# A change to a kernel

A Trainium2 kernel in raw Bass. Each change is traced through the code before it is run; then its result is given, and at the end why.

## The inputs

From the reference program:

~~~python
D_MODEL = 1024
BATCH = 1
SEQ = 1024
DEPTH = 1
DEC_BATCH = 8
DEC_SEQ = 1
PAST_LEN = 8192
PAGE_SIZE = 128
RWKV_HEAD_DIM = 64
RWKV_HEADS = D_MODEL // RWKV_HEAD_DIM
RWKV_WIDTH = RWKV_HEADS * RWKV_HEAD_DIM
LORA_DECAY = max(32, int(round(1.8 * D_MODEL ** 0.5 / 32)) * 32)
LORA_ICLR = max(32, int(round(1.8 * D_MODEL ** 0.5 / 32)) * 32)
LORA_VRES = max(32, int(round(1.3 * D_MODEL ** 0.5 / 32)) * 32)
RWKV_GN_EPS = 64e-5
GLA_HEADS = 4
GLA_KEY_WIDTH = D_MODEL // 2
GLA_VAL_WIDTH = D_MODEL
GLA_DK = GLA_KEY_WIDTH // GLA_HEADS
GLA_DV = GLA_VAL_WIDTH // GLA_HEADS
GLA_GATE_RANK = 16
GLA_GATE_NORMALIZER = 16.0
GLA_CHUNK = 64
GLA_NORM_EPS = 1e-5
FFN_HIDDEN = ((((8 * D_MODEL + 2) // 3) + 255) // 256) * 256
NORM_EPS = 1e-6
SHIFT_SIZES = (RWKV_WIDTH, RWKV_WIDTH, RWKV_WIDTH, LORA_DECAY, LORA_ICLR)
REST_SIZES = (GLA_KEY_WIDTH, GLA_KEY_WIDTH, GLA_VAL_WIDTH, GLA_GATE_RANK, D_MODEL, D_MODEL)
N_SHIFT = sum(SHIFT_SIZES)
def setup_inputs(seed: int = 0) -> dict:
    key = jax.random.key(seed)
    ks = iter(jax.random.split(key, 40))
    f32 = jnp.float32
    def nrm(shape, scale):
        return jax.random.normal(next(ks), shape, f32) * scale
    def unif(shape, lo, hi):
        return jax.random.uniform(next(ks), shape, f32, lo, hi)
    L, Lv, D = DEPTH, DEPTH - 1, D_MODEL
    return {
        'x_prompt': nrm((BATCH, SEQ, D), 1.0),
        'x_sample': nrm((DEC_BATCH, DEC_SEQ, D), 1.0),
        'state_shift': nrm((L, DEC_BATCH, D), 1.0),
        'state_wkv': nrm((L, DEC_BATCH, RWKV_HEADS, RWKV_HEAD_DIM, RWKV_HEAD_DIM), 0.05),
        'state_gla': nrm((L, DEC_BATCH, GLA_HEADS, GLA_DK, GLA_DV), 0.05),
        'norm_mix': 1.0 + nrm((L, D), 0.05),
        'w_in': nrm((L, D, N_IN), D ** -0.5),
        'mu_shift': unif((L, N_SHIFT), 0.0, 1.0),
        'rwkv_w0': unif((L, RWKV_WIDTH), -6.0, -1.0),
        'rwkv_w2': nrm((L, LORA_DECAY, RWKV_WIDTH), 0.5 * LORA_DECAY ** -0.5),
        'rwkv_a0': nrm((L, RWKV_WIDTH), 0.1),
        'rwkv_a2': nrm((L, LORA_ICLR, RWKV_WIDTH), 0.5 * LORA_ICLR ** -0.5),
        'rwkv_k_k': 0.85 + nrm((L, RWKV_WIDTH), 0.05),
        'rwkv_k_a': 1.0 + nrm((L, RWKV_WIDTH), 0.05),
        'rwkv_r_k': nrm((L, RWKV_HEADS, RWKV_HEAD_DIM), 0.1),
        'rwkv_lnx_g': 1.0 + nrm((L, RWKV_WIDTH), 0.05),
        'rwkv_lnx_b': nrm((L, RWKV_WIDTH), 0.01),
        'vres_w1': nrm((Lv, D, LORA_VRES), D ** -0.5),
        'vres_mu': unif((Lv, LORA_VRES), 0.0, 1.0),
        'vres_w2': nrm((Lv, LORA_VRES, RWKV_WIDTH), 0.5 * LORA_VRES ** -0.5),
        'vres_v0': nrm((Lv, RWKV_WIDTH), 0.1),
        'gla_a2': nrm((L, GLA_GATE_RANK, GLA_KEY_WIDTH), GLA_GATE_RANK ** -0.5),
        'gla_ab': nrm((L, GLA_KEY_WIDTH), 0.01),
        'gla_norm_g': 1.0 + nrm((L, GLA_DV), 0.05),
        'w_o': nrm((L, D, D), D ** -0.5),
        'norm_ffn': 1.0 + nrm((L, D), 0.05),
        'ffn_w_gu': nrm((L, D, 2 * FFN_HIDDEN), D ** -0.5),
        'ffn_w_down': nrm((L, FFN_HIDDEN, D), FFN_HIDDEN ** -0.5),
        'norm_final': 1.0 + nrm((D,), 0.05),
    }
def setup_inputs(seed=0):
    import zlib
    import numpy as np
    out = dict(_drawn_inputs(seed))
    spreads = {}
    factors = {'rwkv_lnx_b': 8.0, 'gla_ab': 8.0}
    for name, (base, spread) in spreads.items():
        noise = np.random.default_rng([zlib.crc32(name.encode()), seed]).standard_normal(out[name].shape)
        drawn = base * np.exp(spread * noise) if base else spread * noise
        out[name] = jnp.asarray(drawn.astype(out[name].dtype))
    for name, factor in factors.items():
        out[name] = (out[name] * factor).astype(out[name].dtype)
    return out
~~~

## The kernel

This version passes the check below. Parts that the changes do not touch are left out, as marked.

~~~python
from contextlib import ExitStack
# ... lines 2 to 7 stand in the diff
AX_X = mybir.AxisListType.X
P = 128
D = 1024
KT = D // P
T = 1024
NS = 8
TS = T + NS
XC = T + 2 * NS
HD = 64
NP = D // P
# ... lines 18 to 22 left out
VT = DV // P
CG = 128
NG = T // CG
F = 2816
FT = F // P
# ... lines 28 to 34 left out
TB = [(0, 344), (344, 344), (688, 344)]
PB = [(0, 342), (342, 342), (684, 340)]
LEVELS = [2, 4, 8, 16, 32]
C_ONES, C_BONES, C_ID, C_IDS, C_NIDS = 0, 128, 256, 384, 448
# ... lines 39 to 44 left out
C_DELTA = C_CAUSAL + 128
C_EPS = C_DELTA + NS
NCONST = C_EPS + 3
# ... lines 48 to 51 left out
W_LORA = 4096
WP = 4224
G_Q, G_K, G_V, G_B = 0, 1024, 2048, 4096
WG = 6144
# ... lines 56 to 61 stand in the diff
            return ctx.enter_context(nc.semaphore(name))
        def at(off, *dims):
            n = 1
            for d in dims:
                n *= d
            assert off + n <= 53200
            v = arena[:, off:off + n]
            if len(dims) == 1:
                return v
            names = "abcd"[:len(dims)]
            return v.rearrange("p (" + " ".join(names) + ") -> p " + " ".join(names),
                               **{names[j]: dims[j] for j in range(1, len(dims))})
        XN = at(0, KT, XC)
        MG = at(8320, KT, TS)
        WB = at(16576, WG)
        PAR = at(22720, NP, NPAR)
# ... lines 78 to 82 left out
        SMALL = 23960
        CON = at(24832, NCONST)
        ONES = CON[:, C_ONES:C_ONES + 128]
        BONES = CON[:, C_BONES:C_BONES + 128]
        IDF = CON[:, C_ID:C_ID + 128]
# ... lines 88 to 95 stand in the diff
        N_WLO = at(A0 + 3096, KT, 128)
        N_T0 = at(A0 + 4120, 1 + XC)
        N_WGLO = at(A0 + 5168, KT, 16)
        o = A0
# ... lines 100 to 129 left out
        o = A0
# ... lines 131 to 140 left out
        PPB = [at(aofs + 1024 * j, 8, 2 * CR) for j in range(2)]
        KE = at(take(T), T)
        ldofs = take(TS)
        LD = at(ldofs, TS)
# ... lines 145 to 150 stand in the diff
        GTB = [at(epofs, 8, 2 * CR), at(16576 + WP, 8, 2 * CR)]
        RK = at(take(TS), TS)
        TG = at(take(TS), TS)
        O = at(take(T), T)
# ... lines 155 to 169 left out
        assert max(gla_end, pair_end) <= 53200, (gla_end, pair_end)
        Q_R, Q_KP, Q_V, Q_KK, Q_KA, Q_W = range(6)
        SV = at(SMALL, 6, NP, NS)
        SB = at(SMALL + 384, NP, NS)
        STG = at(SMALL + 448, NP, NS)
# ... lines 175 to 203 stand in the diff
        out_of = [sem(f"bank{b}_evacuated") for b in range(3)]
        sq_ready, sq_used, rs_ready, xn_ready = sem("sq_ready"), sem("sq_used"), sem("rs_ready"), sem("xn_ready")
        v_step = sem("vector_step")
# ... lines 207 to 245 left out
        merged = sem("pair_merged")
        pairs_over = sem("pairs_over")
# ... lines 248 to 267 left out
        st_loaded = sem("sample_state_loaded")
        sv_done = sem("sample_values_transposed")
        sv_ready = sem("sample_values_ready")
        pool_step = sem("gpsimd_step")
        sa_step = sem("sample_vector_step")
        so_ready, so_done = sem("sample_out_ready"), sem("sample_out_transposed")
        osq_ready = sem("sample_root_ready")
# ... lines 275 to 292 stand in the diff
        J_GLA, PER_GLA = 3, 6
        J_PAIR, PER_PAIR = J_GLA + GH * PER_GLA, 10
        J_WO = J_PAIR + NP * PER_PAIR
        J_N2 = J_WO + KT + 1
        J_FFN = J_N2
        J_DOWN = J_FFN + 2 * FT
        J_N3 = J_DOWN + KT + 1
# ... lines 300 to 304 left out
        ends = {(job, b): slot(m) for m, (job, b, kt, n) in enumerate(PRODUCTS) if kt == n - 1}
# ... lines 306 to 311 left out
        def _(sp):
# ... lines 313 to 319 left out
            sp.dma_start(GAINS, gains[:, :, :]).then_inc(par_loaded, 16)
            sp.dma_start(MULO[:, 0:1], mu_lo[:, :]).then_inc(par_loaded, 16)
            sp.dma_start(GPAR, glapar[:, :]).then_inc(par_loaded, 16)
            with sp.Fori(0, GH) as h:
                sp.wait_ge(done[2], h * PER_GLA + (J_GLA - 1))
                sp.dma_start(WB, w_gla[h, :, :]).then_inc(gw_loaded, 16)
                sp.dma_start(GA2[0:16, :], w_gla2[h, :, :]).then_inc(gw_loaded, 16)
            sp.wait_ge(done[2], J_PAIR - 1)
            sp.dma_start(WB[:, 0:WP], w_pair[0, :, :]).then_inc(pw, 16)
# ... lines 329 to 364 stand in the diff
            sp.wait_ge(g_stored, 32 * GH)
            sp.wait_ge(s_stored, 16 * NP)
            sp.wait_ge(shift_stored, 16)
            sp.wait_ge(stored, 16 * (1 + KT))
        @block.gpsimd
        def _(pool):
            pool.wait_ge(xn_ready, KT)
            pool.dma_start(shT[:, :, :], XN[:, :, T - 1:TS]).then_inc(shift_stored, 16)
            with pool.Fori(0, GH) as h:
# ... lines 374 to 387 left out
            nc.gpsimd.tensor_tensor(S1, QQ[:, Q_V, :].unsqueeze(2).to_broadcast([P, HD, HD]),
                                    QQ[:, Q_KP, :].unsqueeze(1).to_broadcast([P, HD, HD]), ALU.mult).then_inc(pool_step, 1)
        @block.tensor
        def _(pe):
            def mm(out, lhsT, rhs, start, stop):
                return nc.tensor.matmul(out, lhsT, rhs, start=start, stop=stop)
            def gate(s, value):
                pe.wait_ge(s, value)
                pe.nop(nofuse=True)
# ... lines 397 to 417 left out
            with pe.Fori(0, GH) as h:
# ... lines 419 to 421 left out
                for b, (c0, n) in enumerate(XT):
                    gate(out_of[b], j0)
                    mm(bank[b][:, 0:n], GA2[0:16, :], GLO[0:16, c0:c0 + n], True, True).then_inc(done[b], 1)
# ... lines 425 to 459 left out
                for c in range(NG):
                    gate(g_sp, h * (NG + 1) + (c + 1))
                    mm(bank[4][:, 0:DV], KTM[:, c, :], VTM[:, c, :], True, True).then_inc(g_sps, 1)
# ... lines 463 to 470 left out
                mm(bank[3][0:NS, 0:P], GK_[:, T:TS], IDF, True, True).then_inc(g_kst, 1)
# ... lines 472 to 511 left out
            def chunk_step(i, c, stage):
# ... lines 513 to 519 left out
                if stage == 1:
# ... lines 521 to 523 left out
                    mm(bank[4][:, 0:HD], YB[c // 8][:, c % 8, :], RH, True, True).then_inc(u_done, 1)
# ... lines 525 to 537 left out
            def head_sums(src, blocks, before):
                for b, (c0, n) in enumerate(blocks):
                    gate(out_of[b], before)
                    mm(bank[b][:, 0:n], BONES, src[:, c0:c0 + n], True, True).then_inc(done[b], 1)
# ... lines 542 to 550 left out
            def chunk_products(i, previous):
# ... lines 552 to 589 left out
                for lv in range(len(LEVELS)):
# ... lines 591 to 608 left out
                    for hf in range(2):
# ... lines 610 to 619 left out
                        for c in range(8):
                            cc = 8 * hf + c
                            last = mm(bank[YBANK[hf]][:, c * CR:(c + 1) * CR], PPB[hf][:, c, :], Y[:, cc, :], True, True)
# ... lines 623 to 630 left out
            with pe.Fori(1, NP) as i:
                for s in range(SLOTS):
                    chunk_step(i - 1, s // 3, s % 3)
                    for m in range(len(PRODUCTS)):
                        if slot(m) == s:
                            projection(i, m)
# ... lines 637 to 694 stand in the diff
                return nc.scalar.activation(out, in_, func, bias=bias, scale=scale)
            for kt in range(KT):
                if kt == 0:
# ... lines 698 to 700 left out
                f(N_SQ[kt % 2], XN[:, kt, 0:TS], ACT.Square).then_inc(sq_ready, 1)
            act.wait_ge(con_loaded, 16)
            act.wait_ge(par_loaded, 16 * 5)
            for b, (c0, n) in enumerate(TB):
                act.wait_ge(done[b], J_NORM)
                f(N_RS[:, c0:c0 + n], bank[b][:, 0:n], ACT.Sqrt, EPS[0], 1.0 / D).then_inc(out_of[b], 1)
            for b, (c0, n) in enumerate(XB):
                act.wait_ge(done[b], J_LO)
                f(N_T0[:, 1 + c0:1 + c0 + n], bank[b][:, 0:n], ACT.Copy, scale=MULO[:, 0:1]).then_inc(mu_ready, 1)
            for b, (c0, n) in enumerate(XB):
                act.wait_ge(done[b], J_GLO)
                nc.scalar.copy(GLO[0:16, c0:c0 + n], bank[b][0:16, 0:n]).then_inc(out_of[b], 1)
            act.wait_ge(lo_ready, 1)
            f(LO[0:64, 0:TS], LO[0:64, 0:TS], ACT.Tanh).then_inc(a_step, 1)
            with act.Fori(0, GH) as h:
# ... lines 716 to 721 left out
                f(E0, E0, ACT.Exp, scale=-1.0).then_inc(a_step, 1)
                act.wait_ge(a_step, h + 2)
                f(E0, E0, ACT.Ln, bias=1.0).then_inc(g_ln, 1)
                for vt in range(VT):
                    for b, (c0, n) in enumerate(XT):
                        act.wait_ge(done[b], j0 + (2 + vt))
                        f(TGB[:, vt, c0:c0 + n], bank[b][:, 0:n], ACT.Tanh, scale=0.5).then_inc(out_of[b], 1)
                act.wait_ge(g_scan, h + 1)
                f(EPG, GB, ACT.Exp, scale=1.0 / GATE_NORM).then_inc(g_exp, 1)
                f(EMG, GB, ACT.Exp, scale=-1.0 / GATE_NORM).then_inc(g_exp, 1)
                f(GDM, GDE, ACT.Exp, scale=1.0 / GATE_NORM).then_inc(g_exp, 1)
                f(GAS, LA[:, T:TS], ACT.Exp, scale=1.0 / GATE_NORM).then_inc(g_exp, 1)
                for tt in range(9):
                    rows = P if tt < 8 else NS
                    act.wait_ge(g_vps, h * 9 + (tt + 1))
                    nc.scalar.copy(VTM[0:rows, tt, :], bank[3 + tt % 2][0:rows, 0:DV]).then_inc(g_v, 1)
                for q in range(2):
                    act.wait_ge(g_kt, h * 2 + (q + 1))
                    nc.scalar.copy(KTM[:, 4 * q:4 * q + 4, :].rearrange("p a b -> p (a b)"), bank[5][:, :]).then_inc(g_ktm, 1)
                for c in range(NG):
                    act.wait_ge(g_sp, h * (NG + 1) + (c + 1))
                    f(SF, SP[c % 2], ACT.Copy, scale=GF[:, c:c + 1]).then_inc(g_sf, 1)
# ... lines 744 to 747 left out
                nc.scalar.copy(GKS[0:NS, :], bank[3][0:NS, 0:P]).then_inc(g_ksm, 1)
                act.wait_ge(g_os, h + 1)
                nc.scalar.copy(OG[:, :, T:TS], bank[6][:, 0:VT * NS].rearrange("p (a b) -> p a b", b=NS)).then_inc(g_og, 1)
                act.wait_ge(g_og, h * (NG + 1) + NG + 1)
                f(GSQ, OG, ACT.Square).then_inc(g_sq, 1)
                for b, (c0, n) in enumerate(TB):
                    act.wait_ge(done[b], j0 + 6)
                    f(E0[:, c0:c0 + n], bank[b][:, 0:n], ACT.Sqrt, EPS[2], 1.0 / DV).then_inc(out_of[b], 1)
            def first_phase(i, s):
                j0 = base(i)
                def tanh(dst, job, b, bias):
                    c0, n = XT[b]
                    act.wait_ge(done[b], j0 + JOB[job])
                    f(dst[:, c0:c0 + n], bank[b][:, 0:n], ACT.Tanh, CUR[:, bias:bias + 1], 0.5).then_inc(out_of[b], 1)
                def mix(job, b, mu):
# ... lines 763 to 766 left out
                    f(T0[:, 1 + c0:1 + c0 + n], bank[b][:, 0:n], ACT.Copy, scale=CUR[:, mu:mu + 1]).then_inc(mu_ready, 1)
                def squares_of_k():
                    act.wait_ge(out_of[2], j0 + 3)
                    f(EM, K, ACT.Square, scale=CUR[:, P_KK:P_KK + 1]).then_inc(ksq, 1)
                def root(b):
                    c0, n = TB[b]
                    act.wait_ge(done[b], j0 + JOB["N"])
                    f(EM[:, c0:c0 + n], bank[b][:, 0:n], ACT.Sqrt).then_inc(out_of[b], 1)
                def decays():
                    act.wait_ge(ldr, i + 1)
                    f(EP[:, :, 1:65], B.rearrange("p (c t) -> p c t", t=CR), ACT.Exp).then_inc(ept, 1)
                    f(SV[:, Q_W, i, :], LD[:, T:TS], ACT.Exp).then_inc(ept, 1)
                def inverse_decays():
                    act.wait_ge(kk_ready, i + 1)
                    f(EM[:, 0:T], B, ACT.Exp, scale=-1.0).then_inc(ept, 1)
# ... lines 782 to 797 left out
            def chunk_side(i, s):
                c = s // 3
                if s % 3 == 0:
                    act.wait_ge(s_ready, i * (NC + 1) + (c + 1))
                    f(SD, SS[c % 2], ACT.Copy, scale=DC[:, c:c + 1]).then_inc(s_scaled, 1)
                if s % 3 == 2 and c % 8 == 7:
                    act.wait_ge(o_done, i * NC + (c + 1))
                    nc.scalar.copy(O[:, (c - 7) * CR:(c + 1) * CR], bank[6 + c // 8][:, :]).then_inc(o_ready, 1)
            def norm_square(i, job):
                act.wait_ge(out_of[2], job)
                f(EM[:, 0:T], O, ACT.Square).then_inc(var_sq, 1)
            def norm_root(i, job):
                for b, (c0, n) in enumerate(PB):
                    act.wait_ge(done[b], job)
                    f(EM[:, c0:c0 + n], bank[b][:, 0:n], ACT.Sqrt, EPS[1], 1.0 / HD).then_inc(out_of[b], 1)
            def second_phase(i, previous):
# ... lines 814 to 825 left out
                for lv in range(len(LEVELS) + 1):
                    for hf in range(2):
                        act.wait_ge(inv_yr, i * 11 + (1 if lv == 0 else 2 * lv + hf))
                        for e in range(2):
                            r = slice(64 * e, 64 * e + 64)
                            nc.scalar.copy(YB[hf][r, :, r], Y[r, 8 * hf:8 * hf + 8, :]).then_inc(inv_yb, 1)
                    for b, (c0, n) in enumerate(XT):
                        if lv != (3, 4, 4)[b]:
                            continue
                        if previous and b == 0:
                            act.wait_ge(merged, i)
                        act.wait_ge(done[b], job + 1)
                        f(TG[:, c0:c0 + n], bank[b][:, 0:n], ACT.Tanh, scale=0.5).then_inc(out_of[b], 1)
# ... lines 839 to 842 left out
            with act.Fori(1, NP) as i:
                act.wait_ge(p_start, i + 1)
                for s in range(SLOTS):
                    chunk_side(i - 1, s)
                    first_phase(i, s)
                first_phase(i, SLOTS)
# ... lines 849 to 885 stand in the diff
            steps = [0]
            def step(ins):
                ins.then_inc(v_step, 1)
                steps[0] += 1
                dve.wait_ge(v_step, steps[0])
            def loop_step(i, per):
# ... lines 892 to 896 left out
                def end(passes):
                    assert n[0] == per, n[0]
# ... lines 899 to 917 left out
            def shift(dst, t0, rest, ready, job):
                for b, (c0, n) in enumerate(XB):
                    dve.wait_ge(mu_ready, ready(b))
                    m = min(n, T - c0)
                    ins = V_.scalar_tensor_tensor(dst[:, c0:c0 + m], bank[b][:, 0:m], rest, t0[:, c0:c0 + m],
                                                  ALU.mult, ALU.add)
                    if b == 2:
                        ins = V_.scalar_tensor_tensor(dst[:, T:TS], bank[b][:, T - c0:TS - c0], rest,
# ... lines 926 to 934 left out
            with dve.Fori(0, GH) as h:
# ... lines 936 to 949 left out
                V_.tensor_tensor(B3, B3, each(GDE, CG), ALU.subtract).then_inc(g_scan, 1)
# ... lines 951 to 954 left out
                for b, (c0, n) in enumerate(XT):
                    dve.wait_ge(done[b], j0 + 4)
                    m = min(n, T - c0)
                    ins = V_.tensor_tensor(GK_[:, c0:c0 + m], bank[b][:, 0:m], EMG[:, c0:c0 + m], ALU.mult)
# ... lines 959 to 961 left out
                for b, (c0, n) in enumerate(XT):
                    dve.wait_ge(done[b], j0 + 5)
                    m = min(n, T - c0)
                    ins = V_.scalar_tensor_tensor(GQ_[:, c0:c0 + m], bank[b][:, 0:m], DK ** -0.5, EPG[:, c0:c0 + m],
# ... lines 966 to 1005 left out
            def first_phase(i, s, st):
# ... lines 1007 to 1018 left out
                def shift_block(dst, job, b, rest):
# ... lines 1020 to 1022 left out
                    ins = V_.scalar_tensor_tensor(dst[:, c0:c0 + m], bank[b][:, 0:m], par1(rest), T0[:, c0:c0 + m],
                                                  ALU.mult, ALU.add)
                    if b == 2:
                        ins = V_.scalar_tensor_tensor(dst[:, T:TS], bank[b][:, T - c0:TS - c0], par1(rest),
# ... lines 1027 to 1085 left out
            def merge(i, job, part, st):
# ... lines 1087 to 1094 left out
                if part == 4:
# ... lines 1096 to 1098 left out
                    V_.tensor_tensor(MG[:, i, 0:T], MG[:, i, 0:T], O, ALU.add).then_inc(merged, 1)
            def second_phase(i, previous, st):
# ... lines 1101 to 1128 left out
                V_.tensor_tensor(X_, over(IDS, NC), X_, ALU.subtract).then_inc(inv_xr, 1)
                V_.tensor_tensor(Y, over(IDS, NC), Y, ALU.subtract).then_inc(inv_yr, 1)
                for lv in range(len(LEVELS)):
# ... lines 1132 to 1142 left out
                    for hf in range(2):
                        cs = slice(8 * hf, 8 * hf + 8)
                        if lv < len(LEVELS) - 1:
                            dve.wait_ge(inv_xd, i * 8 + (2 * lv + hf + 1))
                            V_.tensor_tensor(X_[:, cs, :], X_[:, cs, :],
                                             bank[5 + hf][:, :].rearrange("p (c t) -> p c t", t=CR),
                                             ALU.subtract).then_inc(inv_xr, 1)
                        dve.wait_ge(inv_yd, i * 10 + (2 * lv + hf + 1))
                        V_.tensor_tensor(Y[:, cs, :], Y[:, cs, :],
                                         bank[YBANK[hf]][:, :].rearrange("p (c t) -> p c t", t=CR),
                                         ALU.subtract).then_inc(inv_yr, 1)
# ... lines 1154 to 1169 left out
            for s in range(SLOTS + 1):
                first_phase(0, s, step)
            second_phase(0, False, step)
            with dve.Fori(1, NP) as i:
# ... lines 1174 to 1180 left out
                end(NP - 1)
            for s in range(SLOTS):
                chunk_side(NP - 1, s)
            centre(NP - 1, J_WO - 1, step)
            for part in range(5):
                merge(NP - 1, J_WO, part, step)
# ... lines 1187 to 1192 stand in the diff
                return QQ[:, q, :]
            step(V_.tensor_tensor(S2, S0, over(vec(Q_KK), HD), ALU.mult))
            step(V_.tensor_reduce(SA, S2, AX_X, ALU.add))
            step(V_.tensor_tensor(S2, each(SA, HD), over(vec(Q_KA), HD), ALU.mult))
            step(V_.tensor_tensor(S0, S0, over(vec(Q_W), HD), ALU.mult))
            step(V_.tensor_tensor(S0, S0, S2, ALU.subtract))
            dve.wait_ge(pool_step, 1)
            V_.tensor_tensor(S0, S0, S1, ALU.add).then_inc(state_new, 1)
            dve.wait_ge(state_new, 1)
            step(V_.tensor_tensor(S2, S0, over(vec(Q_R), HD), ALU.mult))
            step(V_.tensor_reduce(OO, S2, AX_X, ALU.add))
            step(V_.tensor_reduce(ST[:, 0:1], OO, AX_X, ALU.add))
            step(V_.tensor_scalar(ST[:, 1:2], ST[:, 0:1], 1.0 / HD, None, ALU.mult))
            step(V_.tensor_scalar(OO, OO, ST[:, 1:2], None, ALU.subtract))
            step(V_.tensor_tensor(OSQ, OO, OO, ALU.mult))
            V_.tensor_reduce(ST[:, 3:4], OSQ, AX_X, ALU.add).then_inc(sa_step, 1)
            dve.wait_ge(osq_ready, 1)
            step(V_.reciprocal(ST[:, 5:6], ST[:, 4:5]))
            for e in range(2):
                V_.tensor_scalar(O2[0:64, e * HD:(e + 1) * HD], OO[64 * e:64 * e + 64, :],
                                 ST[64 * e:64 * e + 64, 5:6], None, ALU.mult).then_inc(so_ready, 1)
            dve.wait_ge(a_step, 2 + GH)
            step(V_.tensor_tensor(SO, SO, each(PAR[:, :, P_LNG], NS), ALU.mult))
            step(V_.tensor_tensor(SO, SO, each(PAR[:, :, P_LNB], NS), ALU.add))
# ... lines 1217 to 1248 stand in the diff
def constants():
    import numpy as np
    c = np.zeros((P, NCONST), np.float32)
    t = np.arange(P) % HD
    j = np.arange(CR)
    eye = np.eye(HD, dtype=np.float32)
    c[:, C_ONES:C_ONES + 128] = 1
    c[:, C_BONES:C_BONES + 128] = np.arange(P)[:, None] // HD == np.arange(P)[None] // HD
    c[:, C_ID:C_ID + 128] = np.eye(P)
# ... lines 1258 to 1262 left out
    head = (np.arange(P)[:, None] // HD == np.arange(P)[None] // HD)
# ... lines 1264 to 1269 left out
    for n, m in enumerate(LEVELS):
        off = (t[:, None] // (2 * m) == j[None] // (2 * m)) & (t[:, None] // m > j[None] // m)
# ... lines 1272 to 1315 left out
        "w_o": np.stack([tiles(a["w_o"][0], m * 128, 128) for m in range(KT)]),
        "w_gu": np.stack([np.concatenate([tiles(wgu, f * 128, 128), tiles(wgu, F + f * 128, 128)], 1)
                          for f in range(FT)]),
        "w_d": np.stack([tiles(wd, m * 128, 128) for m in range(KT)]),
# ... lines 1320 to 1337 left out
~~~

## The check

Each version is built for the chip and then run in the instruction-level simulator with its race detector on. The run must end, and the outputs must be finite and agree with the reference within bounds. A version can fail by a data race, a semaphore race, a deadlock, NaN or inf, wrong values, a read of memory that it has not written, or a refusal by the build. The simulator fills memory that was never written with NaN and refuses most reads of bytes that still belong to an earlier tile.

## Change 1, to the kernel above

~~~diff
--- before.py
+++ after.py
@@ -2,6 +2,7 @@
 import concourse.bass as bass
 from concourse import mybir
 F32 = mybir.dt.float32
+F32R = mybir.dt.float32r
 I32 = mybir.dt.int32
 ACT = mybir.ActivationFunctionType
 ALU = mybir.AluOpType
@@ -56,6 +57,22 @@
 def hybrid_step(nc, xT, prevT, gains, consts, w_lo, w_glo, mu_lo, w_gla, w_gla2, glapar, w_pair, par,
                 gla_s, wkv_s, w_o, w_gu, w_d, yT, shT, wkvp, glap, wkvs, glas):
     with ExitStack() as ctx:
+        def rounded(name, off, n):
+            with ExitStack() as below:
+                if off:
+                    below.enter_context(nc.sbuf_tensor(name + "_below", [P, off], F32))
+                return below.enter_context(nc.sbuf_tensor(name, [P, n], F32R))
+        A0 = 24832 + NCONST + 3 * KT
+        A0 += -A0 % 8
+        WOUT, WFFN = A0 + 8264, 24832 + C_BONES
+        MGHR = [rounded(f"merged_high{kt}", kt * TS, TS) for kt in range(KT)]
+        MGLR = [rounded(f"merged_low{kt}", 8320 + kt * TS, TS) for kt in range(KT)]
+        WOHR = [rounded(f"wo_high{j}", WOUT + 1024 * j, D) for j in range(2)]
+        WOLR = [rounded(f"wo_low{j}", WOUT + 2048 + 1024 * j, D) for j in range(2)]
+        XHR = MGHR
+        XLR = [rounded(f"x_low{kt}", 8256 + kt * TS, TS) for kt in range(KT)]
+        WGHR = [rounded(f"gate_up_high{q}", WFFN + 2048 * q, D) for q in range(2)]
+        WGLR = [rounded(f"gate_up_low{q}", WFFN + 2048 * q + 1024, D) for q in range(2)]
         arena = ctx.enter_context(nc.sbuf_tensor("arena", [P, 53200], F32))
         bank = [ctx.enter_context(nc.psum_tensor(f"bank{n}", [P, 512], F32)) for n in range(8)]
         def sem(name):
@@ -88,8 +105,6 @@
         IDS = CON[:, C_IDS:C_IDS + 64]
         NIDS = CON[:, C_NIDS:C_NIDS + 64]
         GAINS = at(24832 + NCONST, 3, KT)
-        A0 = 24832 + NCONST + 3 * KT
-        A0 += -A0 % 8
         EPS = [CON[:, C_EPS + j:C_EPS + j + 1] for j in range(3)]
         N_SQ = [at(A0 + 1032 * j, TS) for j in range(2)]
         N_RS = at(A0 + 2064, TS)
@@ -145,6 +160,7 @@
         B = at(ldofs, T)
         PP = at(ldofs, NC, CR)
         KP = at(take(TS), TS)
+        KP_END = o
         EM = at(take(TS), TS)
         epofs = take(NC * 65)
         EP = at(epofs, NC, 65)
@@ -175,29 +191,39 @@
         SO = at(SMALL + 512, NP, NS)
         SM_END = SMALL + 576
         assert SM_END <= 24832
-        s_ = A0
-        S0 = at(s_, HD, HD)
-        S1 = at(s_ + 4096, HD, HD)
-        S2 = at(s_ + 8192, HD, HD)
-        QQ = at(s_ + 12288, 6, HD)
-        SA = at(s_ + 12672, HD)
-        OO = at(s_ + 12736, HD)
-        ST = at(s_ + 12800, 8)
-        O2 = at(s_ + 12808, 2 * HD)
-        OSQ = at(s_ + 12936, HD)
-        XN2 = at(0, KT, TS)
+        S0 = at(16576, HD, HD)
+        S1 = at(A0 + 4096, HD, HD)
+        S2 = at(A0, HD, HD)
+        s_ = 16576 + 4096
+        QQ = at(s_, 6, HD)
+        SA = at(s_ + 384, HD)
+        OO = at(s_ + 448, HD)
+        ST = at(s_ + 512, 8)
+        O2 = at(s_ + 520, 2 * HD)
+        OSQ = at(s_ + 648, HD)
+        assert s_ + 712 <= 22720 and KP_END >= A0 + 8192
+        MGH = at(0, KT, TS)
+        assert KP_END == WOUT
+        f_ = WOUT
+        WOH = [at(f_ + 1024 * j, KT, 128) for j in range(2)]
+        WOL = [at(f_ + 2048 + 1024 * j, KT, 128) for j in range(2)]
+        F_SQ = [at(A0 + TS * kt, TS) for kt in range(KT)]
+        F_RS = at(f_ + 4096, TS)
+        XH = at(0, KT, TS)
+        XL = at(8256, KT, TS)
         H = at(16576, KT, TS)
-        f_ = A0
-        WO = [at(f_ + 1024 * j, KT, 128) for j in range(2)]
-        F_SQ = [at(f_ + 2048 + 1032 * j, TS) for j in range(2)]
-        F_RS = at(8320 + 6912, TS)
-        WGU = [at(8320 + 2048 * j, 2, KT, 128) for j in range(2)]
+        w_ = WFFN
+        WGH = [at(w_ + 2048 * j, KT, 128) for j in range(2)]
+        WGL = [at(w_ + 2048 * j + 1024, KT, 128) for j in range(2)]
+        assert C_BONES + 4096 <= C_EPS and C_ONES + 128 <= C_BONES
         f0 = A0
         ACTV = at(f0, FT, TS)
         assert f0 + FT * TS <= 53200, f0
+        KH = FT // 2
+        WD0 = [at(w_ + 2048 * j, KH, 128) for j in range(2)]
         WD = [at(8320 + 4096, FT, 128), at(8320, FT, 128)]
-        Y_SQ = [at(1032 * j, TS) for j in range(2)]
-        Y_RS = at(2064, TS)
+        Y_SQ = [at(TS * kt, TS) for kt in range(KT)]
+        Y_RS = at(WFFN, TS)
         x_loaded, con_loaded, par_loaded = sem("x_loaded"), sem("con_loaded"), sem("par_loaded")
         lo_w_loaded = sem("lo_w_loaded")
         done = [sem(f"bank{b}_done") for b in range(3)]
@@ -275,18 +301,14 @@
         mg_ready = sem("merged_ready")
         h_loaded = sem("h_loaded")
         wo_loaded = [sem(f"wo_loaded{j}") for j in range(2)]
-        wo_used = sem("wo_used")
-        h_ready = sem("h_ready")
-        sq2, sq2_used, rs2 = sem("ffn_square_ready"), sem("ffn_square_used"), sem("ffn_root_ready")
-        xn2_ready = sem("ffn_input_ready")
+        mg_hi, mg_lo = sem("merged_high_ready"), sem("merged_low_ready")
+        wo_hi, wo_lo = sem("wo_high_ready"), sem("wo_low_ready")
+        sq2, sq3 = sem("ffn_square_ready"), sem("final_square_ready")
+        xn2_ready, x_hi, x_lo = sem("ffn_input_ready"), sem("ffn_input_high_ready"), sem("ffn_input_low_ready")
         gu_loaded = [sem(f"gate_up_loaded{j}") for j in range(2)]
-        gu_used = sem("gate_up_used")
-        silu_ready = sem("silu_ready")
-        act_ready = sem("activations_ready")
+        gu_hi, gu_lo = sem("gate_up_high_ready"), sem("gate_up_low_ready")
+        wd0_loaded = [sem(f"first_down_loaded{j}") for j in range(2)]
         wd_loaded = [sem(f"down_loaded{j}") for j in range(2)]
-        wd_used = sem("down_used")
-        y_ready = sem("h_final_ready")
-        sq3, sq3_used, rs3 = sem("final_square_ready"), sem("final_square_used"), sem("final_root_ready")
         yn_ready = sem("y_ready")
         stored, shift_stored = sem("stored"), sem("shift_stored")
         J_NORM, J_LO, J_GLO = 1, 2, 3
@@ -329,36 +351,37 @@
             with sp.Fori(1, NP) as i:
                 sp.wait_ge(done[2], i * PER_PAIR + (J_PAIR - 3))
                 sp.dma_start(WB[:, 0:WP], w_pair[i, :, :]).then_inc(pw, 16)
+            sp.wait_ge(done[2], J_WO - 3)
+            sp.dma_start(S0.rearrange("p a b -> p (a b)"), wkv_s[:, :]).then_inc(st_loaded, 16)
             sp.wait_ge(pairs_over, 1)
-            sp.dma_start(S0.rearrange("p a b -> p (a b)"), wkv_s[:, :]).then_inc(st_loaded, 16)
+            for m in range(2):
+                sp.dma_start(WOL[m], w_o[m, :, :].rearrange("p (k n) -> p k n", n=128)).then_inc(wo_loaded[m], 16)
             sp.wait_ge(state_new, 1)
             sp.dma_start(wkvs[:, :], S0.rearrange("p a b -> p (a b)")).then_inc(stored, 16)
             sp.wait_ge(mg_ready, 1)
-            for m in range(2):
-                sp.dma_start(WO[m], w_o[m, :, :].rearrange("p (k n) -> p k n", n=128)).then_inc(wo_loaded[m], 16)
+            sp.wait_ge(stored, 16)
             for kt in range(KT):
                 sp.dma_start(H[:, kt, :], xT[kt, :, :]).then_inc(h_loaded, 16)
+            for q in range(2):
+                sp.dma_start(WGL[q].rearrange("p k n -> p (k n)"), w_gu[0, :, q * D:(q + 1) * D]).then_inc(gu_loaded[q], 16)
             with sp.Fori(0, KT // 2 - 1) as g:
                 for j in range(2):
                     sp.wait_ge(done[2], g * 2 + (J_WO + 1 + j))
-                    sp.dma_start(WO[j], w_o[g * 2 + (2 + j), :, :].rearrange("p (k n) -> p k n", n=128)
+                    sp.dma_start(WOL[j], w_o[g * 2 + (2 + j), :, :].rearrange("p (k n) -> p k n", n=128)
                                  ).then_inc(wo_loaded[j], 16)
-            sp.wait_ge(done[2], J_WO + KT)
+            with sp.Fori(1, FT) as ft:
+                for q in range(2):
+                    sp.wait_ge(done[2], ft * 2 + (J_FFN - 1 + q))
+                    sp.dma_start(WGL[q].rearrange("p k n -> p (k n)"), w_gu[ft, :, q * D:(q + 1) * D]
+                                 ).then_inc(gu_loaded[q], 16)
             for j in range(2):
-                sp.dma_start(WGU[j].rearrange("p a k n -> p (a k n)"), w_gu[j, :, :]).then_inc(gu_loaded[j], 16)
-            with sp.Fori(0, FT // 2 - 1) as g:
-                for j in range(2):
-                    sp.wait_ge(done[2], g * 4 + (J_FFN + 2 + 2 * j))
-                    sp.dma_start(WGU[j].rearrange("p a k n -> p (a k n)"), w_gu[g * 2 + (2 + j), :, :]
-                                 ).then_inc(gu_loaded[j], 16)
-            sp.dma_start(WD[0].rearrange("p k n -> p (k n)"), w_d[0, :, :]).then_inc(wd_loaded[0], 16)
-            sp.wait_ge(done[2], J_DOWN)
-            sp.dma_start(WD[1].rearrange("p k n -> p (k n)"), w_d[1, :, :]).then_inc(wd_loaded[1], 16)
-            with sp.Fori(0, KT // 2 - 1) as g:
-                for j in range(2):
-                    sp.wait_ge(done[2], g * 2 + (J_DOWN + 1 + j))
-                    sp.dma_start(WD[j].rearrange("p k n -> p (k n)"), w_d[g * 2 + (2 + j), :, :]
-                                 ).then_inc(wd_loaded[j], 16)
+                sp.wait_ge(done[2], J_DOWN - 1 + j)
+                sp.dma_start(WD0[j].rearrange("p k n -> p (k n)"), w_d[0, :, j * KH * P:(j + 1) * KH * P]
+                             ).then_inc(wd0_loaded[j], 16)
+            for m in range(1, KT):
+                if m > 2:
+                    sp.wait_ge(done[2], J_DOWN + m - 1)
+                sp.dma_start(WD[m % 2].rearrange("p k n -> p (k n)"), w_d[m, :, :]).then_inc(wd_loaded[m % 2], 16)
             for kt in range(KT):
                 sp.wait_ge(yn_ready, kt + 1)
                 sp.dma_start(yT[kt, :, :], H[:, kt, :]).then_inc(stored, 16)
@@ -637,58 +660,70 @@
                 chunk_products(i, True)
             for s in range(SLOTS):
                 chunk_step(NP - 1, s // 3, s % 3)
+            for g in range(3):
+                last = nc.tensor.transpose(bank[3][:, g * P:(g + 1) * P],
+                                           SV[:, 2 * g:2 * g + 2, :, :].rearrange("p a b c -> p (a b c)"), IDF)
+            last.then_inc(sv_done, 1)
             pe.wait_ge(o_ready, 2 * NP)
             head_sums(O, PB, J_WO - 2)
             pe.wait_ge(var_sq, NP)
             head_sums(EM[:, 0:T], PB, J_WO - 1)
-            pe.wait_ge(pairs_over, 1)
-            for g in range(3):
-                last = nc.tensor.transpose(bank[3][:, g * P:(g + 1) * P],
-                                           SV[:, 2 * g:2 * g + 2, :, :].rearrange("p a b c -> p (a b c)"), IDF)
-            last.then_inc(sv_done, 1)
             pe.wait_ge(so_ready, 2)
             mm(bank[4][:, 0:64], O2[0:64, :], CON[0:64, C_ID:C_ID + 64], True, True).then_inc(so_done, 1)
-            pe.wait_ge(mg_ready, 1)
+            def split_products(b, n, wh, wl, xh, xl, c0):
+                for kt in range(KT):
+                    hi = wh[:, kt * P:kt * P + P]
+                    xs = [x[kt][:, c0:c0 + n] for x in (xh, xl)]
+                    mm(bank[b][:, 0:n], hi, xs[0], kt == 0, False)
+                    mm(bank[b][:, 0:n], hi, xs[1], False, False)
+                    last = mm(bank[b][:, 0:n], wl[:, kt * P:kt * P + P], xs[0], False, kt == KT - 1)
+                last.then_inc(done[b], 1)
+            pe.wait_ge(mg_lo, 2 * KT)
             with pe.Fori(0, KT // 2) as g:
                 for j in range(2):
-                    gate(wo_loaded[j], g * 16 + 16)
+                    gate(wo_lo, g * 2 + (j + 1))
                     for b, (c0, n) in enumerate(TB):
                         gate(out_of[b], g * 2 + (J_WO + j))
-                        for kt in range(KT):
-                            last = mm(bank[b][:, 0:n], WO[j][:, kt, :], MG[:, kt, c0:c0 + n], kt == 0, kt == KT - 1)
-                        last.then_inc(done[b], 1)
-            def mean_square(sq, used, bufs, before):
+                        split_products(b, n, WOHR[j], WOLR[j], MGHR, MGLR, c0)
+            def mean_square(sq, bufs, before):
                 for kt in range(KT):
                     pe.wait_ge(sq, kt + 1)
                     for b, (c0, n) in enumerate(TB):
                         if kt == 0:
                             pe.wait_ge(out_of[b], before)
-                        last = mm(bank[b][:, 0:n], ONES, bufs[kt % 2][:, c0:c0 + n], kt == 0, kt == KT - 1)
+                        last = mm(bank[b][:, 0:n], ONES, bufs[kt][:, c0:c0 + n], kt == 0, kt == KT - 1)
                         if kt == KT - 1:
                             last.then_inc(done[b], 1)
-                        elif b == 2:
-                            last.then_inc(used, 1)
-            mean_square(sq2, sq2_used, F_SQ, J_N2 - 1)
-            pe.wait_ge(xn2_ready, KT)
-            with pe.Fori(0, FT // 2) as g:
-                for j in range(2):
-                    gate(gu_loaded[j], g * 16 + 16)
-                    for q in range(2):
-                        for b, (c0, n) in enumerate(TB):
-                            gate(out_of[b], g * 4 + (J_FFN + 2 * j + q))
-                            for kt in range(KT):
-                                last = mm(bank[b][:, 0:n],
-                                          WGU[j][:, q, kt, :], XN2[:, kt, c0:c0 + n], kt == 0, kt == KT - 1)
-                            last.then_inc(done[b], 1)
-            with pe.Fori(0, KT // 2) as g:
-                for j in range(2):
-                    gate(wd_loaded[j], g * 16 + 16)
+            mean_square(sq2, F_SQ, J_N2 - 1)
+            pe.wait_ge(x_lo, KT)
+            with pe.Fori(0, FT) as ft:
+                for q in range(2):
+                    gate(gu_lo, ft * 2 + (q + 1))
                     for b, (c0, n) in enumerate(TB):
-                        gate(out_of[b], g * 2 + (J_DOWN + j))
-                        for kt in range(FT):
-                            last = mm(bank[b][:, 0:n], WD[j][:, kt, :], ACTV[:, kt, c0:c0 + n], kt == 0, kt == FT - 1)
+                        gate(out_of[b], ft * 2 + (J_FFN + q))
+                        split_products(b, n, WGHR[q], WGLR[q], XHR, XLR, c0)
+            for j in range(2):
+                pe.wait_ge(wd0_loaded[j], 16)
+                for b, (c0, n) in enumerate(TB):
+                    if j == 0:
+                        pe.wait_ge(out_of[b], J_DOWN)
+                    for kt in range(KH):
+                        last = mm(bank[b][:, 0:n], WD0[j][:, kt, :], ACTV[:, j * KH + kt, c0:c0 + n],
+                                  j + kt == 0, j == 1 and kt == KH - 1)
+                    if j == 1:
                         last.then_inc(done[b], 1)
-            mean_square(sq3, sq3_used, Y_SQ, J_N3 - 1)
+            def down(m, odd, loads):
+                gate(wd_loaded[odd], loads)
+                for b, (c0, n) in enumerate(TB):
+                    gate(out_of[b], m + J_DOWN)
+                    for kt in range(FT):
+                        last = mm(bank[b][:, 0:n], WD[odd][:, kt, :], ACTV[:, kt, c0:c0 + n], kt == 0, kt == FT - 1)
+                    last.then_inc(done[b], 1)
+            with pe.Fori(0, KT // 2 - 1) as g:
+                down(g * 2 + 1, 1, g * 16 + 16)
+                down(g * 2 + 2, 0, g * 16 + 16)
+            down(KT - 1, 1, 16 * (KT // 2))
+            mean_square(sq3, Y_SQ, J_N3 - 1)
         @block.scalar
         def _(act):
             def f(out, in_, func, bias=0.0, scale=1.0):
@@ -849,37 +884,65 @@
                 second_phase(i, True)
             for s in range(SLOTS):
                 chunk_side(NP - 1, s)
-            norm_square(NP, J_WO - 1)
-            norm_root(NP, J_WO)
             act.wait_ge(sv_done, 1)
             for g in range(3):
                 for q in range(2):
                     for e in range(2):
                         nc.scalar.copy(QQ[64 * e:64 * e + 64, 2 * g + q, :],
                                        bank[3][64 * q:64 * q + 64, g * P + 64 * e:g * P + 64 * e + 64]).then_inc(sv_ready, 1)
+            norm_square(NP, J_WO - 1)
+            norm_root(NP, J_WO)
+            act.wait_ge(merged, NP)
+            for kt in range(KT):
+                nc.scalar.copy(MGHR[kt][:, 0:T], MG[:, kt, 0:T]).then_inc(mg_hi, 1)
             act.wait_ge(sa_step, 1)
             f(ST[:, 4:5], ST[:, 3:4], ACT.Sqrt, EPS[1], 1.0 / HD).then_inc(osq_ready, 1)
             act.wait_ge(so_done, 1)
             nc.scalar.copy(SO.rearrange("p a b -> p (a b)"), bank[4][:, 0:64]).then_inc(a_step, 1)
-            def squares(bufs, ready, used, job):
-                for kt in range(KT):
-                    act.wait_ge(out_of[2], job + kt + 1)
-                    if kt >= 2:
-                        act.wait_ge(used, kt - 1)
-                    f(bufs[kt % 2], H[:, kt, :], ACT.Square).then_inc(ready, 1)
-            def roots(dst, job):
+            def wo_high(m):
+                act.wait_ge(wo_loaded[m % 2], 16 * (m // 2 + 1))
+                nc.scalar.copy(WOHR[m % 2][:, :], WOL[m % 2].rearrange("p k n -> p (k n)")).then_inc(wo_hi, 1)
+            wo_high(0)
+            wo_high(1)
+            act.wait_ge(mg_ready, 1)
+            for kt in range(KT):
+                nc.scalar.copy(MGHR[kt][:, T:TS], MG[:, kt, T:TS]).then_inc(mg_hi, 1)
+            def squares(bufs, ready, job, kt):
+                act.wait_ge(out_of[2], job + kt + 1)
+                f(bufs[kt], H[:, kt, :], ACT.Square).then_inc(ready, 1)
+            def inverse_roots(dst, job):
                 for b, (c0, n) in enumerate(TB):
                     act.wait_ge(done[b], job)
-                    f(dst[:, c0:c0 + n], bank[b][:, 0:n], ACT.Sqrt, EPS[0], 1.0 / D).then_inc(out_of[b], 1)
-            squares(F_SQ, sq2, sq2_used, J_WO)
-            roots(F_RS, J_N2)
-            with act.Fori(0, FT) as ft:
+                    f(dst[:, c0:c0 + n], bank[b][:, 0:n], ACT.Ln, EPS[0], 1.0 / D).then_inc(out_of[b], 1)
+                for b, (c0, n) in enumerate(TB):
+                    act.wait_ge(out_of[b], job)
+                    f(dst[:, c0:c0 + n], dst[:, c0:c0 + n], ACT.Exp, scale=-0.5).then_inc(rs_ready, 1)
+            for kt in range(KT):
+                if kt + 2 < KT:
+                    wo_high(kt + 2)
+                squares(F_SQ, sq2, J_WO, kt)
+            inverse_roots(F_RS, J_N2)
+            def gate_up_high(ft, q):
+                act.wait_ge(gu_loaded[q], ft * 16 + 16)
+                nc.scalar.copy(WGHR[q][:, :], WGL[q].rearrange("p k n -> p (k n)")).then_inc(gu_hi, 1)
+            def silu(ft):
                 for b, (c0, n) in enumerate(TB):
                     act.wait_ge(done[b], ft * 2 + (J_FFN + 1))
                     f(ACTV[:, ft, c0:c0 + n], bank[b][:, 0:n], ACT.Silu).then_inc(out_of[b], 1)
+            gate_up_high(0, 0)
+            for kt in range(KT):
+                act.wait_ge(xn2_ready, kt + 1)
+                nc.scalar.copy(XHR[kt][:, :], XL[:, kt, :]).then_inc(x_hi, 1)
+            with act.Fori(0, FT - 1) as ft:
+                gate_up_high(ft, 1)
+                silu(ft)
+                gate_up_high(ft + 1, 0)
+            gate_up_high(FT - 1, 1)
+            silu(FT - 1)
             act.wait_ge(done[2], J_DOWN)
-            squares(Y_SQ, sq3, sq3_used, J_DOWN)
-            roots(Y_RS, J_N3)
+            for kt in range(KT):
+                squares(Y_SQ, sq3, J_DOWN, kt)
+            inverse_roots(Y_RS, J_N3)
         @block.vector
         def _(dve):
             V_ = nc.vector
@@ -1187,6 +1250,10 @@
             dve.wait_ge(s_stored, 16 * NP)
             dve.wait_ge(merged, NP)
             V_.memset(ST, 0.0).then_inc(pairs_over, 1)
+            for kt in range(KT):
+                dve.wait_ge(mg_hi, kt + 1)
+                V_.tensor_tensor(MGLR[kt][:, 0:T], MG[:, kt, 0:T], MGHR[kt][:, 0:T].bitcast(F32),
+                                 ALU.subtract).then_inc(mg_lo, 1)
             dve.wait_ge(sv_ready, 12)
             dve.wait_ge(st_loaded, 16)
             def vec(q):
@@ -1217,32 +1284,50 @@
             step(V_.tensor_tensor(SO, SO, SB, ALU.add))
             step(V_.scalar_tensor_tensor(SO, STG, 1.0, SO, ALU.add, ALU.mult))
             V_.tensor_tensor(MG[:, :, T:TS], MG[:, :, T:TS], SO, ALU.add).then_inc(mg_ready, 1)
+            for kt in range(KT):
+                dve.wait_ge(mg_hi, KT + kt + 1)
+                V_.tensor_tensor(MGLR[kt][:, T:TS], MG[:, kt, T:TS], MGHR[kt][:, T:TS].bitcast(F32), ALU.subtract).then_inc(mg_lo, 1)
+            def wo_low(m):
+                dve.wait_ge(wo_hi, m + 1)
+                V_.tensor_tensor(WOLR[m % 2][:, :], WOL[m % 2].rearrange("p k n -> p (k n)"), WOHR[m % 2][:, :].bitcast(F32), ALU.subtract).then_inc(wo_lo, 1)
+            wo_low(0)
             dve.wait_ge(h_loaded, 16 * KT)
-            with dve.Fori(0, KT) as m:
+            for m in range(KT):
+                if m + 1 < KT:
+                    wo_low(m + 1)
                 for b, (c0, n) in enumerate(TB):
                     dve.wait_ge(done[b], m + (J_WO + 1))
                     V_.scalar_tensor_tensor(H[:, m, c0:c0 + n], bank[b][:, 0:n], 0.5, H[:, m, c0:c0 + n],
                                             ALU.mult, ALU.add).then_inc(out_of[b], 1)
-            for b in range(3):
-                dve.wait_ge(out_of[b], J_N2)
-            step(V_.reciprocal(F_RS, F_RS))
-            for kt in range(KT):
-                V_.scalar_tensor_tensor(XN2[:, kt, :], H[:, kt, :], GAINS[:, 1, kt:kt + 1], F_RS,
-                                        ALU.mult, ALU.mult).then_inc(xn2_ready, 1)
-            with dve.Fori(0, FT) as ft:
+            def gate_up_low(job, q):
+                dve.wait_ge(gu_hi, job + 1)
+                V_.tensor_tensor(WGLR[q][:, :], WGL[q].rearrange("p k n -> p (k n)"), WGHR[q][:, :].bitcast(F32), ALU.subtract).then_inc(gu_lo, 1)
+            def up(ft):
                 for b, (c0, n) in enumerate(TB):
                     dve.wait_ge(out_of[b], ft * 2 + (J_FFN + 1))
                     dve.wait_ge(done[b], ft * 2 + (J_FFN + 2))
                     V_.tensor_tensor(ACTV[:, ft, c0:c0 + n], bank[b][:, 0:n], ACTV[:, ft, c0:c0 + n],
                                      ALU.mult).then_inc(out_of[b], 1)
+            dve.wait_ge(rs_ready, 3)
+            for kt in range(KT):
+                V_.scalar_tensor_tensor(XL[:, kt, :], H[:, kt, :], GAINS[:, 1, kt:kt + 1], F_RS,
+                                        ALU.mult, ALU.mult).then_inc(xn2_ready, 1)
+            for kt in range(KT):
+                dve.wait_ge(x_hi, kt + 1)
+                V_.tensor_tensor(XLR[kt][:, :], XL[:, kt, :], XHR[kt][:, :].bitcast(F32), ALU.subtract).then_inc(x_lo, 1)
+            gate_up_low(0, 0)
+            with dve.Fori(0, FT - 1) as ft:
+                gate_up_low(ft * 2 + 1, 1)
+                gate_up_low(ft * 2 + 2, 0)
+                up(ft)
+            gate_up_low(2 * FT - 1, 1)
+            up(FT - 1)
             with dve.Fori(0, KT) as m:
                 for b, (c0, n) in enumerate(TB):
                     dve.wait_ge(done[b], m + (J_DOWN + 1))
                     V_.tensor_tensor(H[:, m, c0:c0 + n], bank[b][:, 0:n], H[:, m, c0:c0 + n],
                                      ALU.add).then_inc(out_of[b], 1)
-            for b in range(3):
-                dve.wait_ge(out_of[b], J_N3)
-            step(V_.reciprocal(Y_RS, Y_RS))
+            dve.wait_ge(rs_ready, 6)
             for kt in range(KT):
                 V_.scalar_tensor_tensor(H[:, kt, :], H[:, kt, :], GAINS[:, 2, kt:kt + 1], Y_RS,
                                         ALU.mult, ALU.mult).then_inc(yn_ready, 1)
~~~

### Trace

1. Hunks in order.
 - F32R is added. `rounded` makes float32r views at fixed offsets; A0 moves up, and WOUT and WFFN are added.
 - KP_END is recorded.
 - S0, QQ, ST, O2 and OSQ move to 16576 and above; S2 moves to A0. WO, WG, F_SQ, F_RS, Y_SQ and Y_RS are re-placed, and WD0 is new.
 - Semaphores: `mg_hi/lo`, `wo_hi/lo`, `x_hi/lo`, `gu_hi/lo` and `wd0_loaded` are new; the "used" ones go. `rs_ready` gains increments.
 - SP: S0 loads earlier, WOL at `pairs_over`, and the gate/up and down loads are reordered.
 - PE: the SV transposes move ahead of the head sums and lose `pairs_over`. Matmuls are split into three, and down job 0 is cut in halves.
 - ACT and DVE: high and low parts are made, and Ln/Exp replaces Sqrt and reciprocal.

2. Views. `rounded` allocates a filler of `off` words and then the view, frees both, and the arena follows. On a stack allocator the view lies at arena word `off`. TS is 1032, or 4128 bytes, a multiple of 32; 8320*4, 8256*4 and 24960*4 are multiples of 32 too, and A0 is a multiple of 8 words. MGHR spans 0..8256, MGLR 8320..16576 exactly over MG, XLR 8256..16512 exactly over XL. Each low view lies over its own source, so the subtraction is elementwise in place at equal dtype width. The views agree with the arena names.

3. Operands. `split_products` uses WOHR, WOLR, MGHR and MGLR, all F32R, with n = 344 inside one bank. Every one is written by an ACT copy or DVE subtract whose output is F32R, so the rounding is done by the producer. Bank flags: start only at kt = 0, first product; stop only at kt = 7, third. The dropped term low*low is tiny, so values stand.

4. WO loop for deadlock. PE needs `wo_lo` m+1. DVE gives `wo_low(0)`, then `wo_low(m+1)` before evacuating m. ACT gives `wo_high(0)`, `wo_high(1)`, then `wo_high(kt+2)` before square kt. m = 0: DVE waits `wo_hi` 2, already issued. m = 3: it waits 5, issued at kt = 2, whose load needs done[2] = J_WO+3, meaning job 2; job 2 needs `wo_lo` 3 and job 1 evacuated, both given before m = 3. m = 6: it waits 8, issued at kt = 5. No cycle. WOL is reloaded after done[2] = J_WO+1+j+2g, so PE has finished with that slot, and WOHR is rewritten only after that load.

5. Before WO: ACT does `mg_hi` 1..8 after `merged` NP. DVE waits those and gives `mg_lo` 1..8, then the sample work. ACT serves `sa_step`, then `so_done`; PE reaches `so_ready` after the head sums, which ACT's norm steps served. `mg_ready` comes after `a_step`, the sample copies follow, and PE waits `mg_lo` 16. H loads over S0 only after `mg_ready` and `stored` 16. This closes.

6. Does WG destroy live constants? WGH[0] starts at 24960, past ONES; the end 24832+4224 is at most C_EPS by the assert, so EPS and GAINS survive. IDF and BONES are lost, but their last use is the O2 product and the head sums, both before `mg_ready`, which SP waits on. No live constant is hit.

7. FFN. After mean_square done is J_FFN. Reload ft = 1, q = 0 waits J_FFN+1 and q = 1 waits J_FFN+2: job finished each time. At ft = 21 they wait J_FFN+41 and J_FFN+42. ACT copies run 0,1,2,..,43 and DVE asks `gu_hi` job+1 in that order. DVE asks for job 2ft+2 before `up(ft)`; that copy follows silu(ft), which needs only gate job 2ft. PE's up job needs silu(ft) and `gu_lo` 2ft+2, both earlier. No cycle. XHR overwrites MGHR after `rs_ready` 3, past every WO product.

8. Down. WD0 pieces are 11*128 = 1408 words in 2048-word slots, loaded after J_DOWN-1 and J_DOWN. m = 3 waits J_DOWN+2, when job 1 has released WD[1]. Counts: m = 1,3,5,7 want 16,32,48,64; m = 2,4,6 want 16,32,48 on slot 0. Y_SQ, 0..8256, stays below WD at 8320. Y_RS lies over WD0[0], read long before. F_SQ ends at A0+8256, below WOUT = A0+8264; F_RS ends at WOUT+5128, clear of all WO slots.

9. Roots: Ln raises `out_of`, the ACT wait on that count precedes the in-place Exp, and `rs_ready` reaches 3 then 6. The name existed already; no printed line raises it before, though lines are left out.

10. Early S0 and QQ. S0 (16576..20672) lies on the pair weights; SP waits done[2] = J_WO-3, the same release point as the pair loop gives at i = 8. QQ (20672..21056) meets GTB[1] from 20800; ACT writes it after `sv_done`, which PE raises after its last chunk step, and the Trainium skill says matmuls complete in program order. PE's reads of GTB are over.

11. Removed wait. The transposes write bank[3] with no `pairs_over`. Could DVE or ACT still be reading bank[3] from the last chunk? Printed chunk lines show banks 4, 6 and 7; the users of bank[3] in `chunk_step` and their waits are left out. The PSUM page makes such an overlap a collision. Not decided by print.

12. Same removal, second effect: `sv_ready` no longer implies `pairs_over`. GpSimd writes S1 at A0+4096..A0+8192, over pair buffers below KP_END. Pool's own waits before S1 are left out; if only `sv_ready` stands there, S1 can land while merge runs. Also undecided.

13. MGHR over XN: PE's reads of XN are past by `merged` NP. The GpSimd store of XN raises `shift_stored`, waited in print only at SP's end; whatever ordered it before the old XN2 writes is left out, and the new writer is ACT and earlier. PAR and SMALL stay intact until H, as H loads after `mg_ready`.

14. Weighing. Every printed count, slot and in-place pair closes. The riskiest new access is the early transposed SV with its consequences for bank[3] and S1; on print, PE's own chunk waits and `sv_done` close what can be seen. If it fails, an unordered access through the lost `pairs_over` wait or the XN store is the likeliest form. The forecast is a pass with moderate confidence.

Verdict before the run: it passes the check (chance of passing: 60 in 100).

### Result

The version passed the check.

## Why change 1 passed

A near version read memory that it had not written, or went out of bounds:

~~~text
RuntimeError: Attempt to read data for sbuf tensor arena (id: 69) accessed memory that's potentially conflicting with
  - merged_high0 (line 64, 
~~~

From that version to this one (the hunks that bear on the fault; 10 others are left out):

~~~diff
--- before.py
+++ after.py
@@ -947,5 +942,5 @@
             act.wait_ge(done[2], J_DOWN)
             for kt in range(KT):
-                squares(Y_SQ, sq3, sq3_used, J_DOWN, kt)
+                squares(Y_SQ, sq3, J_DOWN, kt)
             inverse_roots(Y_RS, J_N3)
         @block.vector
@@ -1258,5 +1253,5 @@
             for kt in range(KT):
                 dve.wait_ge(mg_hi, kt + 1)
-                V_.tensor_tensor(MGLR[kt][:, 0:T], MG[:, kt, 0:T], MGH[:, kt, 0:T],
+                V_.tensor_tensor(MGLR[kt][:, 0:T], MG[:, kt, 0:T], MGHR[kt][:, 0:T].bitcast(F32),
                                  ALU.subtract).then_inc(mg_lo, 1)
             dve.wait_ge(sv_ready, 12)
@@ -1292,8 +1287,8 @@
             for kt in range(KT):
                 dve.wait_ge(mg_hi, KT + kt + 1)
-                V_.tensor_tensor(MGLR[kt][:, T:TS], MG[:, kt, T:TS], MGH[:, kt, T:TS], ALU.subtract).then_inc(mg_lo, 1)
+                V_.tensor_tensor(MGLR[kt][:, T:TS], MG[:, kt, T:TS], MGHR[kt][:, T:TS].bitcast(F32), ALU.subtract).then_inc(mg_lo, 1)
             def wo_low(m):
                 dve.wait_ge(wo_hi, m + 1)
-                V_.tensor_tensor(WOLR[m % 2][:, :], WOL[m % 2].rearrange("p k n -> p (k n)"), WOH[m % 2].rearrange("p k n -> p (k n)"), ALU.subtract).then_inc(wo_lo, 1)
+                V_.tensor_tensor(WOLR[m % 2][:, :], WOL[m % 2].rearrange("p k n -> p (k n)"), WOHR[m % 2][:, :].bitcast(F32), ALU.subtract).then_inc(wo_lo, 1)
             wo_low(0)
             dve.wait_ge(h_loaded, 16 * KT)
@@ -1307,5 +1302,5 @@
             def gate_up_low(job, q):
                 dve.wait_ge(gu_hi, job + 1)
-                V_.tensor_tensor(WGLR[q][:, :], WGL[q].rearrange("p k n -> p (k n)"), WGH[q].rearrange("p k n -> p (k n)"), ALU.subtract).then_inc(gu_lo, 1)
+                V_.tensor_tensor(WGLR[q][:, :], WGL[q].rearrange("p k n -> p (k n)"), WGHR[q][:, :].bitcast(F32), ALU.subtract).then_inc(gu_lo, 1)
             def up(ft):
                 for b, (c0, n) in enumerate(TB):
~~~

The place easiest to break is reading back a rounded high half. ACT writes it under one name, `nc.scalar.copy(MGHR[kt][:, 0:T], MG[:, kt, 0:T])`, while `MGH = at(0, KT, TS)` names the same bytes through `arena`. The near version subtracted `MGH[:, kt, 0:T]`. Its message refuses a read of "sbuf tensor arena" as potentially conflicting with `merged_high0`. The first such read in DVE order is likely that one, since the message does not name the instruction. This version reads `MGHR[kt][:, 0:T].bitcast(F32)`, and does the same for `WOHR`, `WGHR` and `XHR`: the name that wrote last is the name that is read.

The deciding rule comes from the message and the check's statement about an earlier tile's bytes; equal addresses are not enough.

The low halves keep it too. Each subtract reads `MG`, `WOL`, `WGL` or `XL` through `arena` and writes the low view over it, PE reads the low view, and later loads, or the write of `XL`, rewrite through `arena` before any `arena` read. `Y_SQ`, `ACTV` and `WD` are likewise written through `arena` before PE reads them.

The near diff as printed also drops the `sq3_used` argument of the final squares; the message does not point at that.

The trace in hindsight. The forecast was right. No step's conclusion proves false here; step 6 only slips in writing that the end 24832+4224 is at most C_EPS, since the assert bounds the offset, 4224, and so the end is at most 24832+C_EPS. The deciding point was only half made: step 2 settled that addresses coincide ("The views agree with the arena names") and step 3 who writes the F32R operands, but neither checked under which name DVE reads the high halves, and step 14 ranked the early `SV` transposes as riskiest instead. Recounted and standing: `wo_hi` 2, 5 and 8; reload waits J_FFN+41 and J_FFN+42; QQ 20672..21056 against GTB from 20800; `F_RS` ending at WOUT+5128. Steps 9, 11, 12 and 13 rested on left-out lines; the pass shows that the checker met no fault from `rs_ready`, `bank[3]`, S1 or the `XN` store, while the chip was not run.

To carry over. When a change lays float32r tensors over an arena's bytes, check for each read that it uses the name under which those bytes were last written, not merely the same address.
